# A change to a kernel

A Trainium2 kernel in Tile. Each change is traced through the code before it is run; then its result is given, and at the end why.

## The inputs

From the reference program:

~~~python
D_MODEL = 1024
BATCH = 1
SEQ = 512
DEPTH = 2
CHUNK = 64
N_MIXERS = 2
N_CONV_LAYERS = (DEPTH + 1) // 2
N_SSD_LAYERS = DEPTH // 2
N_MOD = 6
EPS = 1e-6
SC_WIDTH = 3
M_EXPAND = 2
M_D_INNER = M_EXPAND * D_MODEL
M_HEAD_DIM = 64
M_N_HEADS = M_D_INNER // M_HEAD_DIM
M_N_GROUPS = 8
M_HEADS_PER_GROUP = M_N_HEADS // M_N_GROUPS
M_D_STATE = 128
M_CONV_WIDTH = 4
M_CONV_DIM = M_D_INNER + 2 * M_N_GROUPS * M_D_STATE
M_IN_DIM = M_D_INNER + M_CONV_DIM + M_N_HEADS
SSD_CHUNK = CHUNK
D_FF = -(-8 * D_MODEL // (3 * 256)) * 256
DEPTH_2 = 1
HEAD_DIM = 64
A_HEADS = 8
A_KV_HEADS = 2
A_WINDOW = 128
B_HEADS = 8
B_KV_GROUPS = 2
CMP_BLOCK = 32
CMP_STRIDE = 16
CMP_HIDDEN = 256
SLC_BLOCK = 64
SLC_TOPK = 16
NSA_WINDOW = 512
NUM_BUCKETS = 32
MAX_DISTANCE = 128
D_FF_2 = 2816
CONV_WIDTH = 3
Q_BLOCK = 128
NEG = -1e30
BIG = 1e30
A_Q_DIM = A_HEADS * HEAD_DIM
A_KV_DIM = A_KV_HEADS * HEAD_DIM
B_Q_DIM = B_HEADS * HEAD_DIM
B_KV_DIM = B_KV_GROUPS * HEAD_DIM
def setup_inputs(seed=0):
    out = dict(first_inputs(seed))
    for name, value in second_inputs(seed + 1).items():
        if name != "x":
            out[name + "_2"] = value
    return out
def setup_inputs(seed=0):
    import zlib
    import numpy as np
    out = dict(_drawn_inputs(seed))
    spreads = {}
    factors = {'m_conv_b': 7.031,
     'm_d': 3.149,
     'm_norm_g': 8.0,
     'norm_mix_2': 8.0,
     'attn_sinks_2': 64.0,
     'cmp_pos_k_2': 8.0,
     'cmp_pos_v_2': 11.042,
     'norm_ffn_2': 4.268,
     'conv_b_2': 8.0}
    for name, (base, spread) in spreads.items():
        noise = np.random.default_rng([zlib.crc32(name.encode()), seed]).standard_normal(out[name].shape)
        drawn = base * np.exp(spread * noise) if base else spread * noise
        out[name] = __import__('jax').numpy.asarray(drawn.astype(out[name].dtype))
    for name, factor in factors.items():
        out[name] = (out[name] * factor).astype(out[name].dtype)
    return out
~~~

## The kernel

This version passes the check below. Parts that the changes do not touch are left out, as marked.

~~~python
import math
from contextlib import ExitStack
import numpy as np
import concourse.bass as bass
import concourse.tile as tile
from concourse import mybir
from concourse._compat import with_exitstack
from concourse.masks import make_identity
import concourse._compat as _compat
def _warn_once_fixed(msg, *args, **kwargs):
    pass
_compat.warn_once_per_call_stack = _warn_once_fixed
# ... lines 13 to 22 left out
OP = mybir.AluOpType
# ... lines 24 to 26 left out
T = 512
FF = 2816
KD = 8
KF = 22
def dram(ap, off, pat):
    return bass.AP(tensor=ap.tensor, offset=ap.offset + off, ap=pat)
class WeightStream:
    def __init__(self, nc, pool, raw_bufs, split_bufs):
        self.nc, self.pool = nc, pool
        self.rb, self.sb = raw_bufs, split_bufs
        self.items, self.subs = [], []
        self.loaded = self.split = self.used = 0
    def add(self, loads, shape, subs):
        self.items.append({"loads": loads, "shape": shape, "raw": None})
        for s in subs:
            self.subs.append((len(self.items) - 1, s))
    def add_in(self, w, cols, kd=KD, group=128):
        n = sum(c for _, c in cols)
        row = w.shape[-1]
        loads, o = [], 0
        for c0, c in cols:
            loads.append(((slice(None), slice(o, o + c)), dram(w, c0, [[row, 128], [128 * row, kd], [1, c]])))
            o += c
        subs = [(slice(None), slice(j, min(j + group, n))) for j in range(0, n, group)]
        self.add(loads, [kd, n], subs)
    def add_out(self, w, half, k0, nk):
        row = w.shape[-1]
        src = dram(w, k0 * 128 * row + half * 512, [[row, 128], [128 * row, nk], [1, 512]])
        subs = [(slice(j, min(j + 2, nk)), slice(None)) for j in range(0, nk, 2)]
        self.add([((slice(None), slice(None)), src)], [nk, 512], subs)
    def _load(self, upto):
        while self.loaded < min(upto + 1, len(self.items)):
            it = self.items[self.loaded]
            a, b = it["shape"]
            raw = self.pool.tile([128, 2048], F32, name="wraw", bufs=self.rb)
# ... lines 62 to 65 left out
    def _split(self, upto):
        while self.split < min(upto + 1, len(self.subs)):
# ... lines 68 to 71 left out
            h = self.pool.tile([128, 1024], F32R, name="wh", bufs=self.sb)
            l = self.pool.tile([128, 1024], F32R, name="wl", bufs=self.sb)
            h = h[:, :a * b].rearrange("p (a b) -> p a b", b=b)
            l = l[:, :a * b].rearrange("p (a b) -> p a b", b=b)
            self.nc.scalar.activation(h, raw, AF.Copy)
            self.nc.vector.tensor_tensor(l, raw, h.bitcast(F32), OP.subtract)
# ... lines 78 to 84 left out
    def get(self, ahead=None):
        k = self.used
        self.used += 1
        self._split(k + (self.sb - 1 if ahead is None else ahead))
        return self.subs[k][1]
@with_exitstack
def kernel_body(ctx: ExitStack, tc: tile.TileContext, I, out, stop=None):
    nc = tc.nc
    pe, act, dve, pool, sync = nc.tensor, nc.scalar, nc.vector, nc.gpsimd, nc.sync
    const = ctx.enter_context(tc.tile_pool(name="const", bufs=1))
    wpool = ctx.enter_context(tc.tile_pool(name="wpool", bufs=3))
    keep = ctx.enter_context(tc.tile_pool(name="keep", bufs=1))
    phase = {}
    dpool = ctx.enter_context(tc.tile_pool(name="dpool", bufs=1, space=bass.MemoryType.DRAM))
    ctx.enter_context(tc.manual_schedule())
    ws = WeightStream(nc, wpool, 2, 4)
    def ps(name="ps"):
        return phase["psum"][1].tile([128, 512], F32, name=name, bufs=phase["banks"][name])
    def open_pool(key, name, **kw):
        st = ExitStack()
        phase[key] = (st, st.enter_context(tc.tile_pool(name=name, bufs=1, **kw)))
# ... lines 106 to 110 left out
    def close_pool(key):
        phase.pop(key)[0].close()
    def work(shape, name, bufs=1, dt=F32):
        return phase["work"][1].tile(shape, dt, name=name, bufs=bufs)
    def hidden():
        return phase["hid"][1].tile([128, T], F32, name="hid", bufs=phase["nhid"])
    def tmp(name="t512", bufs=None, n=512, dt=F32):
        return work([128, n], name, bufs or phase.get("ntmp", 4), dt)
    def col(name="c1", bufs=8, n=1):
        return keep.tile([128, n], F32, name=name, bufs=bufs)
    open_psum("psum0", ps=5, py=2, pf=1)
    ident = const.tile([128, 128], F32, name="ident")
    make_identity(nc, ident)
    ones = const.tile([128, 128], F32, name="ones")
    nc.gpsimd.memset(ones, 1.0)
    def plan():
        def outw(w, nk):
            for half in range(2):
                for k in range(0, nk, 4):
                    ws.add_out(w, half, k, min(4, nk - k))
        for j in range(4):
            for g in (1, 2, 0):
                ws.add_in(I["a_w_in"], [(g * D + j * 256, 256)])
        outw(I["a_w_out"], 8)
        for j in range(0, KF // 2):
            ws.add_in(I["f_w_in"][0], [(j * 256, 256)])
            ws.add_in(I["f_w_in"][0], [(FF + j * 256, 256)])
        outw(I["f_w_out"][0], KF)
        ws.add_in(I["m_w_in"][0], [(6144, 32)])
        for g in range(8):
            ws.add_in(I["m_w_in"][0], [(2048 + 256 * g, 256)])
            ws.add_in(I["m_w_in"][0], [(4096 + 128 * g, 128), (5120 + 128 * g, 128)])
            ws.add_in(I["m_w_in"][0], [(256 * g, 256)])
        outw(I["m_w_out"][0], 16)
        for j in range(0, KF // 2):
            ws.add_in(I["f_w_in"][1], [(j * 256, 256)])
# ... lines 147 to 163 stand in the diff
            ws.add_in(I["w_up_a_2"][0], [(512 * h, 512)], kd=4, group=256)
        for c0 in range(3096, 4120, 256):
            ws.add_in(w2, [(c0, 256)])
        for h in range(2):
            ws.add_in(I["w_up_b_2"][0], [(512 * h, 512)], kd=4, group=256)
        outw(I["w_out_2"], 8)
        w2 = I["w_ffn_in_2"][0]
        for j in range(0, KF // 2):
            ws.add_in(w2, [(j * 256, 256)])
            ws.add_in(w2, [(FF + j * 256, 256)])
        outw(I["w_ffn_out_2"], KF)
    plan()
    def columns(src, rows, name, where=const):
        dst = where.tile([128, rows], F32, name=name)
        r0 = 0
        while r0 < rows:
            n = min(128, rows - r0)
            t = tmp(n=128, name="tcol", bufs=2)
            pool.dma_start(t[:n], dram(src, r0 * 128, [[128, n], [1, 128]]))
            p = ps()
            pe.transpose(p[:, :n], t[:n], ident[:n, :n])
            dve.tensor_copy(dst[:, r0:r0 + n], p[:, :n])
# ... lines 186 to 190 left out
    sync.dma_start(t8, dram(I["c"], 0, [[128, 8], [1, 128]]))
    p0 = ps()
    pe.transpose(p0[:, :8], t8, ident[:8, :8])
# ... lines 194 to 196 left out
    def ada_load(p, kt, bufs=1):
        t = work([128, 2048], "big", bufs)
        (sync if p == 0 else pool).dma_start(t, dram(I["ada_w"], kt * 128 * 12288 + p * 2048, [[12288, 128], [1, 2048]]))
        return t
    def ada_step(p, kt, raw):
        if kt == 0:
            ada_begin(p)
            ada_ps[p] = ps("py")
        for q in range(4):
            pe.matmul(ada_ps[p][32 * q:32 * q + 32, :], c_col[:, kt:kt + 1].to_broadcast([128, 32]),
                      raw[:, q * 512:(q + 1) * 512], start=(kt == 0), stop=(kt == 7),
                      tile_position=(0, 32 * q))
    class Ada:
        def __init__(self, pieces, bufs):
            self.todo = [(p, kt) for p in pieces for kt in range(8)]
            self.bufs, self.ready = bufs, []
            for _ in range(bufs):
                self.load()
        def load(self):
            n = len(self.ready)
            if n < len(self.todo):
                self.ready.append(ada_load(*self.todo[n], self.bufs))
        def step(self):
            if self.todo:
                p, kt = self.todo.pop(0)
                ada_step(p, kt, self.ready.pop(0))
# ... lines 223 to 226 left out
    def ada_begin(p):
        b, g = (work([128, 512], "yg", 4) for _ in range(2))
        one = col("ones_sel", 2)
# ... lines 230 to 233 left out
        for q in range(4):
            n = 2 * p + q // 2
            i, s, k = n // 6, (n // 3) % 2, n % 3
            sync.dma_start(b[32 * q:32 * q + 1, :], dram(I["ada_b"], (4 * p + q) * 512, [[512, 1], [1, 512]]))
            if k:
                sync.dma_start(g[32 * q:32 * q + 1, :],
                               dram(I["norm_g"], (4 * i + 2 * s + k - 1) * D + (q % 2) * 512, [[512, 1], [1, 512]]))
            if k == 1:
                pool.memset(one[32 * q:32 * q + 32], 1.0)
    def ada_end(p):
        b, g, one = ada_in.pop(p)
        o = work([128, 512], "yg", 4)
        dve.tensor_tensor(o, ada_ps.pop(p), b, OP.add)
        dve.scalar_tensor_tensor(o, o, one, g, op0=OP.add, op1=OP.mult)
# ... lines 248 to 250 left out
    def row(name, n):
        t = work([128, D], name)
        pool.dma_start(t, dram(mod[0:1, 0:1], n * D, [[0, 128], [1, D]]))
        return t
    def bcast(name, src, off, n=D):
        t = work([128, n], name)
        pool.dma_start(t, dram(src, off, [[0, 128], [1, n]]))
        return t
    x = []
    saved = dpool.tile([T, D], F32, name="saved")
    def open_x(name, src):
        open_pool("x", name, side="right")
        x[:] = [phase["x"][1].tile([128, D + 1], F32, name=f"x{b}") for b in range(4)]
        for b in range(4):
            pool.memset(x[b][:, D:], 32.0 * math.sqrt(EPS))
            sync.dma_start(x[b][:, :D], dram(src, b * 128 * D, [[D, 128], [1, D]]))
# ... lines 267 to 271 left out
    def rsqrt(v, n=1):
        y = col(f"r{n}", 4, n)
        pool.tensor_tensor(y, v, mhalf[:, :n], OP.pow)
        return y
    def mean_square(src, n, name="ms"):
        m = col(name, 6)
        junk = work([128, D + 1], "junk", 1, BF16)
        act.activation(junk[:, :n], src, AF.Square, scale=1.0 / 32.0, accum_out=m)
        return m
    class Split:
        def __init__(self):
            self.h = [keep.tile([128, 4, T], F32R, name=f"xh{i}") for i in range(2)]
            self.l = [keep.tile([128, 4, T], F32R, name=f"xl{i}") for i in range(2)]
            self.first = []
# ... lines 286 to 304 left out
        dve.tensor_scalar(d, ident, r, None, op0=OP.mult)
# ... lines 306 to 330 left out
    def gemm_in(X, w, p, n=128, nk=KD, o=0):
        wh, wl = w
# ... lines 333 to 338 left out
    def gemm_half(X, w, p, n, half):
        wh, wl = w
# ... lines 341 to 346 left out
    class First:
        def __init__(self, X, ns):
            self.X, self.ns, self.w, self.p = X, ns, [], []
# ... lines 350 to 355 left out
        def end(self):
# ... lines 357 to 366 left out
        return gemm_in(X, ws.get(), ps(), n=n)
    TAIL = 4
    def gemm_out(hid, nk, half_done, tail_done):
        for half in range(2):
            banks = [ps(t) for t in (("py", "py", "pf", "ps") if half else ("ps",) * 4)]
            parts = {}
# ... lines 373 to 402 left out
    def sublayer_out(hid, nk, G, A, B, first=None, gain=None, save=False):
# ... lines 404 to 501 left out
    def swiglu(X, fill=None):
# ... lines 503 to 520 left out
    def ssd(X):
        wp = phase["work"][1]
        G, R, P = 8, 4, 64
# ... lines 524 to 540 left out
        S = [128, 4, 32]
# ... lines 542 to 636 left out
        def turn_b(g):
# ... lines 638 to 641 left out
            bt = d["bt"] = work([128, 384], "bt")
# ... lines 643 to 656 left out
        def part3(g):
            d = st[g]
            hs = slice(4 * g, 4 * g + 4)
# ... lines 660 to 678 left out
            p = ps("py")
# ... lines 680 to 704 left out
        def part6(g):
            d = st.pop(g)
            p = ps()
            for c in range(4):
                pe.matmul(p[:, cut(c)], d["r"][:, c:c + 1].to_broadcast([128, 128]), ident, start=True, stop=True)
            for j in range(2):
                h = hidden()
                f = 2 * g + j
                dve.scalar_tensor_tensor(h, d[f"z{j}"], mnorm[:, f:f + 1], p, op0=OP.mult, op1=OP.mult)
                hid.append(h)
# ... lines 715 to 757 left out
    def bias_tables():
# ... lines 759 to 764 left out
        pool.dma_start(last, dram(I["rel_bias_table_2"], 31 * 16 + 8, [[0, 32], [1, 8]]))
        dve.tensor_tensor(tab[:32, 8:], tab[:32, 8:], last, OP.subtract)
        for k in range(2):
            p = ps("pf")
            pe.matmul(p[:8, :384], tab[:, 8 * k:8 * k + 8], oh[:, 1024 + 512 * k:1024 + 512 * k + 384], start=True, stop=True)
            r = work([8, 384], "brow8", 2)
            act.activation(r, p[:8, :384], AF.Copy)
            pool.dma_start(bias_row[8 * k:8 * k + 8, :], r)
        pool.dma_start(bias_rep, dram(bias_row[0:1, 0:1], 0, [[0, 128], [384, 16], [1, 384]]))
        for s0 in range(0, 55, 28):
            p = ps("pf")
# ... lines 776 to 779 left out
            act.activation(cmp_bias[:, :, s0:s0 + n].rearrange("p h s -> p s h"),
                           p[:, :8 * n].rearrange("p (s h) -> p s h", h=8), AF.Copy)
    def attention(X):
        att = phase["att"][1]
        yB = att.tile([128, 4, T], F32, name="yB")
        def near_bias(k):
            t = work([128, 8, 256], "bias")
            pool.dma_start(t, dram(bias_rep[0:1, 0:1, 0:1], 127 + 8 * k * 384, [[16 * 384 - 1, 128], [384, 8], [1, 256]]))
# ... lines 788 to 790 left out
        pool.dma_start(sink, dram(I["attn_sinks_2"], 0, [[0, 128], [1, 8]]))
        nsink = work([128, 8], "nsink")
        pool.tensor_scalar(nsink, sink, -1.0, None, op0=OP.mult)
# ... lines 794 to 797 left out
        pool.affine_select(late, late, pattern=[[0, 1]], compare_op=OP.is_ge, fill=0.0, base=-31, channel_multiplier=1)
        w2k = work([128, 2, 128], "w2k")
        w2v = work([128, 2, 64], "w2v")
        for e in range(2):
            pool.dma_start(w2k[:, :, 64 * e:64 * e + 64], dram(I["cmp_w2_k_2"], 0, [[64, 128], [64 * 128, 2], [1, 64]]))
        pool.dma_start(w2v, dram(I["cmp_w2_v_2"], 0, [[64, 128], [64 * 128, 2], [1, 64]]))
        val = {}
        def halves(e):
            return slice(64 * e, 64 * e + 64), slice(64 - 64 * e, 128 - 64 * e)
        def q_stack(p, g):
            r = []
            a, b = halves(g)
            for e in range(2):
                t = work([128, T], "qs", 8, F32R)
                o = halves(e)[0]
                act.activation(t[a], p[o], AF.Copy, scale=0.125)
                dve.scalar_tensor_tensor(t[b], p[o], 0.125, t[a].bitcast(F32), op0=OP.mult, op1=OP.subtract)
                r.append(t)
            return r
        def k_stack(p, n):
            l = work([128, T], f"kl{n}", 1, F32R)
            r = []
            for g in range(2):
                h = work([128, T], f"kh{n}", 2, F32R)
                a, b = halves(g)
                act.activation(h[a], p[a], AF.Copy)
                act.activation(h[b], p[a], AF.Copy)
                dve.tensor_tensor(l[a], p[a], h[a].bitcast(F32), OP.subtract)
                r.append((h, l))
            return r
        def qk(out, q, k, g, keys):
            a = halves(g)[0]
            pe.matmul(out, q, k[0][:, keys], start=True, stop=False)
            pe.matmul(out, q[a], k[1][a, keys], start=False, stop=True)
        def v_copy(p):
            t = tmp()
            act.activation(t, p, AF.Copy)
            return t
        def v_stack(t, n):
            q = ps()
            for c in range(4):
                pe.transpose(q[:, 128 * c:128 * c + 128], t[:, 128 * c:128 * c + 128], ident)
            v = work([128, 2, 4, 128], f"v{n}", 1, F32R)
            q4 = q.rearrange("p (c g e) -> p g c e", c=4, g=2)
            for g in range(2):
                act.activation(v[:, g, :, :64], q4[:, g], AF.Copy)
# ... lines 844 to 850 stand in the diff
                pe.matmul(p[:n], a, X.H(kt), start=(kt == 0), stop=False)
                pe.matmul(p[:n], a, X.L(kt), start=False, stop=False)
# ... lines 853 to 916 stand in the diff
                        pe.matmul(p[:32, 64 * g:64 * g + 64], hT[:, 64 * j + 32 * g:64 * j + 32 * g + 32], w2v[:, j, :],
                                  start=(j == 0), stop=(j == 1))
# ... lines 919 to 925 stand in the diff
                self.pairs = pairs
            def H(self, kt):
                return self.pairs[kt // 2][0][:, kt % 2, :]
            def L(self, kt):
                return self.pairs[kt // 2][1][:, kt % 2, :]
        def fillers():
            b = []
# ... lines 933 to 981 stand in the diff
            for h in range(2):
                a = []
                for _ in range(4):
                    yield from gemm_steps(b)
                    t = att.tile([128, T], F32, name="ga", bufs=8)
                    act.activation(t, b.pop(), AF.Tanh, scale=0.5)
                    a.append(t)
                for i in range(4):
                    if i % 2 == 0:
                        w = ws.get()
                    yield from gemm_steps(b, X=YA, nk=4, w=w, o=128 * (i % 2))
                    dve.scalar_tensor_tensor(a[i], a[i], 1.0, b.pop(), op0=OP.add, op1=OP.mult)
                ga.extend(a)
            for i in range(8):
                yield from gemm_steps(b)
                if i % 2 == 0:
                    t = att.tile([128, 2, T], F32R, name="ya", bufs=4).bitcast(F32)
                act.activation(t[:, i % 2], b.pop(), AF.Tanh, scale=0.5)
# ... lines 1000 to 1014 stand in the diff
                self.nk = {"a": 256 if qb else 128, "c": 32}.get(kind, 128 * (qb + 1))
                self.nb = max(1, self.nk // 128)
                self.per = min(4, 512 // self.nk)
                self.hs = slice(4 * g, 4 * g + 4)
# ... lines 1019 to 1024 stand in the diff
                    q = val["qA"]
                else:
                    drain(f"qB{g}")
                    q = val[f"qB{g}"]
                    if "b" not in bias:
                        bias["b"] = near_bias(1)
                q = [t[:, 128 * qb:128 * qb + 128] for t in (q[4 * g:4 * g + 4] if kind == "a" else q)]
                p = ps()
                if i == 0:
                    n = self.n = col("m4", 4, 4)
                    self.mf = col("mf", 2, 4) if nk > 256 else None
                n = self.n
                if kind == "c":
                    drain("kc")
                    k = val["kc"]
                    for r in range(4):
                        qk(p[:, 32 * r:32 * r + 32], q[r], k[g], g, slice(0, 32))
                    P = work([128, 4, 32], "Pc", 2)
                    self.P = P
                    s0 = 24 - 8 * qb
                    pool.memset(P[:, :, 31:], -1e30)
                    dve.tensor_tensor(P[:, :, :31], p[:, :128].rearrange("p (r c) -> p r c", r=4)[:, :, :31],
                                      cmp_bias[:, self.hs, s0:s0 + 31], OP.add)
                    dve.tensor_reduce(n, P, axis=mybir.AxisListType.X, op=OP.max)
                    dve.tensor_tensor(P, P, n[:, :, None].to_broadcast([128, 4, 32]), OP.subtract)
                    return
                key = {"a": "kA", "s": "ks", "w": "kw"}[kind]
                drain(key)
                ks = val[key][g]
                bt = bias["a" if kind == "a" else "b"]
                near = min(nk, 256)
                far = nk - near
                k0 = (qb + 1) * 128 - nk
                for r in range(self.per * i, self.per * i + self.per):
                    o = p[:, (r % self.per) * nk:(r % self.per) * nk + nk]
                    qk(o, q[r], ks, g, slice(k0, k0 + nk))
                Pi = work([128, T], "P", 8)
# ... lines 1062 to 1088 stand in the diff
                if kind == "c":
                    dve.tensor_reduce(z, self.P, axis=mybir.AxisListType.X, op=OP.add)
                if kind == "a":
                    dve.tensor_tensor(z, z, self.e, OP.add)
                dve.reciprocal(z, z)
                if kind != "a":
                    drain("gates")
                    dve.tensor_tensor(z, z, val["gates"][:, self.qb, "csw".index(kind), self.hs], OP.mult)
                if kind == "c" and self.qb == 0:
                    dve.tensor_scalar(z, z, late, None, op0=OP.mult)
                d = self.d = work([128, 4, 128], "wdiag", 1)
                dve.tensor_tensor(d, ident[:, None, :].to_broadcast([128, 4, 128]), z[:, :, None].to_broadcast([128, 4, 128]),
                                  OP.mult)
            def turn(self, c):
                n = min(128, self.nk)
                p = ps()
                for r in range(4):
                    P = self.P[:, r, :] if self.kind == "c" else self.P[r]
                    pe.matmul(p[:n, 128 * r:128 * r + 128], P[:, n * c:n * c + n], self.d[:, r, :], start=True, stop=True)
                h = work([128, T], "pth", 2, F32R)
                l = work([128, T], "ptl", 2, F32R)
                act.activation(h[:n], p[:n], AF.Copy)
                dve.tensor_tensor(l[:n], p[:n], h[:n].bitcast(F32), OP.subtract)
                self.t[c] = h[:n], l[:n]
            def values(self, c):
                kind, g, qb, nb = self.kind, self.g, self.qb, self.nb
                key = {"a": "vA", "c": "vc", "s": "vs", "w": "vw"}[kind]
                drain(key)
                if kind in "ac" and c == 0:
                    Y[0] = ps("py")
                kb0 = qb + 1 - nb if kind == "a" else 0
                v = val[key][:, g, :] if kind == "c" else val[key][:, g, kb0 + c, :]
                h, l = self.t.pop(c)
                pe.matmul(Y[0], v, h, start=(kind in "ac" and c == 0), stop=False)
                pe.matmul(Y[0], v, l, start=False, stop=(kind in "aw" and c == nb - 1))
                if kind in "aw" and c == nb - 1:
                    return self.collect, Y[0]
            def collect(self, Yb):
                g, qb = self.g, self.qb
                t = tmp()
                act.activation(t[:64], Yb[64:], AF.Copy)
                cols = slice(128 * qb, 128 * qb + 128)
                y = work([128, 2, 128], "s") if self.kind == "a" else yB[:, 2 * g:2 * g + 2, cols]
                for e in range(2):
                    dve.tensor_tensor(y[64 * e:64 * e + 64], Yb[:64].rearrange("p (f e t) -> p f e t", f=2, e=2)[:, :, e],
                                      t[:64].rearrange("p (f e t) -> p f e t", f=2, e=2)[:, :, e], OP.add)
                if self.kind == "a":
                    if qb == 0:
                        yA.append([att.tile([128, 2, T], F32R, name="ya", bufs=4) for _ in range(2)])
                    h, l = yA[g]
                    act.activation(h[:, :, cols], y, AF.Copy)
                    dve.tensor_tensor(l[:, :, cols], y, h[:, :, cols].bitcast(F32), OP.subtract)
                    done["Y"] += 1
        Y = [None]
        val["qA"] = []
        for _ in range(4):
            val["qA"] += q_stack(gx(X), len(val["qA"]) // 4)
        val["kA"] = k_stack(gx(X), 0)
        t = v_copy(gx(X))
        open_psum("psum1", ps=4, py=2, pf=2)
        units = [Unit("a", g, qb) for g in range(2) for qb in range(4)]
        units += [Unit(k, g, qb) for g in range(2) for qb in range(4) for k in "csw"]
        pieces = [(u, c) for u in units for c in range(u.nb)]
        due, tasks, first = {}, {}, 0
        for u in units:
            due[first - 3] = due.get(first - 3, []) + [u]
            first += u.nb
        slot = None
        for d in sorted(due, reverse=True):
            for u in reversed(due[d]):
                for i in reversed(range(u.banks)):
                    slot = d if slot is None or d < slot else slot
# ... lines 1161 to 1177 stand in the diff
                    done["S"] += 1
            if i == -3:
# ... lines 1180 to 1191 stand in the diff
    PER_SLOT = 2
    def pace(i):
        return 6 if i < 14 else 4
    class Split4:
        def __init__(self, y, name):
            self.h = work([128, 4, T], name + "h", 1, F32R)
            self.l = work([128, 4, T], name + "l", 1, F32R)
            act.activation(self.h, y, AF.Copy)
            dve.tensor_tensor(self.l, y, self.h.bitcast(F32), OP.subtract)
        def H(self, kt):
            return self.h[:, kt, :]
        def L(self, kt):
            return self.l[:, kt, :]
    def merge(yB, ga, gb):
        YB = Split4(yB, "yb")
        hid = []
        for k in range(8):
            if k % 2 == 0:
                w = ws.get()
            p = gemm_in(YB, w, ps(), nk=4, o=128 * (k % 2))
            h = hidden()
            dve.scalar_tensor_tensor(h, gb[k], 1.0, p, op0=OP.add, op1=OP.mult)
            dve.tensor_tensor(h, h, ga[k], OP.add)
            hid.append(h)
# ... lines 1216 to 1218 left out
    ws._load(ws.rb - 1)
    params = iter((
# ... lines 1221 to 1226 left out
        lambda: columns(I["cmp_pos_k_2"], 16, "pos_k"),
        lambda: columns(I["cmp_pos_v_2"], 16, "pos_v"),
# ... lines 1229 to 1232 left out
    for kt in range(8):
        ada_step(0, kt, raws[kt])
        cols.append(next(params)())
    aconv, mconv, mconvb, mnorm, cw2, cb2, pos_k, pos_v = cols
    o = ada_end(0)
    A = []
    for q in (2, 3):
        p = ps()
        pe.matmul(p, ones[32 * q:32 * q + 1, :], o[32 * q:32 * q + 1, :], start=True, stop=True)
        A.append(p)
# ... lines 1243 to 1250 left out
    for b in range(4):
        if b < 2:
            tp[b] = turn(b, dg[b], B, X, "py")
# ... lines 1254 to 1267 left out
    def fill_a(k):
        for _ in range(4 * (k + 1) // 3 - 4 * k // 3):
            ada.step()
    for j in range(0, 8, 2):
        k = 3 * (j // 2)
        cs = []
        for _ in range(2):
            p = gx(X)
            t = tmp()
            act.activation(t, p, AF.Copy)
            cs.append(t)
        fill_a(k)
        ys = []
        for i in range(2):
            p = gx(X)
            u = tmp()
            dve.tensor_tensor(u, cs[i], p, OP.mult)
            f = j + i
            ys.append(conv(u, [aconv[:, 8 * k + f:8 * k + f + 1] for k in range(3)], 0.0))
        fill_a(k + 1)
        for i in range(2):
            p = gx(X)
            h = hidden()
            dve.tensor_tensor(h, ys[i], p, OP.mult)
            hid.append(h)
# ... lines 1293 to 1307 left out
    open_pool("work", "w2")
# ... lines 1309 to 1329 left out
    att = attention(X)
# ... lines 1331 to 1391 left out
~~~

## The check

Each version is built for the chip and then run in the instruction-level simulator with its race detector on. The run must end, and the outputs must be finite and agree with the reference within bounds. A version can fail by a data race, a semaphore race, a deadlock, NaN or inf, wrong values, a read of memory that it has not written, or a refusal by the build. The simulator fills memory that was never written with NaN and refuses most reads of bytes that still belong to an earlier tile. Tile gives a tile its slot at its first write; tiles of one tag take their slots in the order in which the code first writes them, while other ready work may be reordered; a deadlock over slots is found when the kernel is built.

## Change 1, to the kernel above

~~~diff
--- before.py
+++ after.py
@@ -147,17 +147,22 @@
             ws.add_in(I["f_w_in"][1], [(FF + j * 256, 256)])
         outw(I["f_w_out"][1], KF)
         w2 = I["w_in_2"][0]
+        def cmp_w1(w, i):
+            ws.add([((slice(None), slice(None)), dram(w, i * 512 * 256, [[256, 128], [128 * 256, 4], [1, 256]]))],
+                   [4, 256], [(slice(None), slice(None))])
+        def w1_stages():
+            for i in range(4):
+                yield lambda: cmp_w1(I["cmp_w1_k_2"], i)
+                yield lambda: cmp_w1(I["cmp_w1_v_2"], i)
         for c0 in (0, 256, 512, 1280):
             ws.add_in(w2, [(c0, 256)])
-        for w in (I["cmp_w1_k_2"], I["cmp_w1_v_2"]):
-            for k in range(0, 16, 8):
-                ws.add([((slice(None), slice(None)), dram(w, k * 128 * 256, [[256, 128], [128 * 256, 8], [1, 256]]))],
-                       [8, 256], [(slice(0, 4), slice(None)), (slice(4, 8), slice(None))])
-        for c0 in (768, 1536):
-            ws.add_in(w2, [(c0, 256)])
-        ws.add_in(w2, [(2048, 24)])
-        for c0 in (1792, 1024):
-            ws.add_in(w2, [(c0, 256)])
+        stages = w1_stages()
+        for c0, n in ((1536, 128), (1664, 128), (2048, 24), (768, 128)):
+            next(stages)()
+            ws.add_in(w2, [(c0, n)])
+            next(stages)()
+        for c0, n in ((896, 128), (1792, 256), (1024, 256)):
+            ws.add_in(w2, [(c0, n)])
         for h in range(2):
             for c0 in (2072, 2328):
                 ws.add_in(w2, [(512 * h + c0, 256)])
@@ -844,7 +849,7 @@
                 dve.tensor_tensor(v[:, g, :, 64:], q4[:, g], v[:, g, :, :64].bitcast(F32), OP.subtract)
             return v
         def gemm_steps(out, n=128, X=X, nk=KD, w=None, o=0):
-            wh, wl = w or ws.get()
+            wh, wl = w or ws.get(2)
             p = ps("pf")
             for kt in range(nk):
                 a, b = wh[:, kt, o:o + n], wl[:, kt, o:o + n]
@@ -853,64 +858,69 @@
                 pe.matmul(p[:n], b, X.H(kt), start=False, stop=(kt == nk - 1))
                 yield
             out.append(p)
-        def compress_steps(z, pos, key):
-            parts = {}
-            def prepare(s):
-                blk = work([128, 4, 2, 32], "blk")
-                bh = work([128, 4, 64], "blkh", 1, F32R)
-                bl = work([128, 4, 64], "blkl", 1, F32R)
+        class Compress:
+            def __init__(self, z, pos, key):
+                self.z, self.pos, self.key = z, pos, key
+                t = att.tile([128, T], F32, name="ga", bufs=8)
+                u = att.tile([128, T], F32, name="ga", bufs=8)
+                self.blk = t[:, :256]
+                self.h, self.l = u[:, :256].bitcast(F32R), u[:, 256:].bitcast(F32R)
+                self.prepare(0)
+            def prepare(self, s):
+                blk = self.blk.rearrange("p (m g c) -> p m g c", m=4, g=2)
                 pool.memset(blk[:, :, :, 31:], 0.0)
                 for g in range(2):
-                    a = z[g][:, 8 * s:8 * s + 8]
+                    a = self.z[g][:, 8 * s:8 * s + 8]
                     a = bass.AP(tensor=a.tensor, offset=a.offset, ap=[list(a.ap[0]), [2, 4], [16, 31]])
-                    dve.tensor_tensor(blk[:, :, g, :31], a, pos[:, 4 * s:4 * s + 4, None].to_broadcast([128, 4, 31]), OP.add)
-                b2 = blk.rearrange("p m g c -> p m (g c)")
-                act.activation(bh, b2, AF.Copy)
-                dve.tensor_tensor(bl, b2, bh.bitcast(F32), OP.subtract)
-                parts[s] = bh, bl
-            prepare(0)
-            yield
-            p = ps("pf")
-            for s in range(4):
-                wh, wl = ws.get()
-                bh, bl = parts[s]
+                    dve.tensor_tensor(blk[:, :, g, :31], a, self.pos[:, 4 * s:4 * s + 4, None].to_broadcast([128, 4, 31]),
+                                      OP.add)
+                act.activation(self.h, self.blk, AF.Copy)
+                dve.tensor_tensor(self.l, self.blk, self.h.bitcast(F32), OP.subtract)
+            def stage(self, s):
+                wh, wl = ws.get(2)
+                if s == 0:
+                    self.p = ps("py")
+                p = self.p[:64, :256]
                 for j in range(4):
-                    k = 4 * s + j
-                    pe.matmul(p[:64, :256], bh[:, j, :], wh[:, j, :], start=(k == 0), stop=False)
-                    pe.matmul(p[:64, :256], bl[:, j, :], wh[:, j, :], start=False, stop=False)
-                    pe.matmul(p[:64, :256], bh[:, j, :], wl[:, j, :], start=False, stop=(k == 15))
+                    c = slice(64 * j, 64 * j + 64)
+                    pe.matmul(p, self.h[:, c], wh[:, j, :], start=(s == 0 and j == 0), stop=False)
+                    pe.matmul(p, self.l[:, c], wh[:, j, :], start=False, stop=False)
+                    pe.matmul(p, self.h[:, c], wl[:, j, :], start=False, stop=(s == 3 and j == 3))
                 if s < 3:
-                    prepare(s + 1)
-                yield
-            h = work([128, 256], "blk")[:64]
-            u = work([128, 4, 64], "blkl", 1, F32R).bitcast(F32).rearrange("p a b -> p (a b)")[:64]
-            act.activation(h, p[:64, :256], AF.Copy)
-            act.activation(u, p[:64, :256], AF.Square)
-            dve.tensor_scalar(u, u, 0.044715, 1.0, op0=OP.mult, op1=OP.add)
-            dve.tensor_tensor(u, u, h, OP.mult)
-            act.activation(u, u, AF.Tanh, scale=math.sqrt(2 / math.pi))
-            dve.scalar_tensor_tensor(h, u, 1.0, h, op0=OP.add, op1=OP.mult)
-            yield "next"
-            p = ps("pf")
-            for j in range(2):
-                pe.transpose(p[:, 64 * j:64 * j + 64], h[:, 128 * j:128 * j + 128], ident[:64, :64])
-            hT = work([128, 4, 64], "blkh", 1, F32R).bitcast(F32).rearrange("p a b -> p (a b)")
-            act.activation(hT[:, :128], p[:, :128], AF.Copy, scale=0.5)
-            yield "next"
-            p = ps("pf")
-            if key == "kc":
+                    self.prepare(s + 1)
+                else:
+                    self.gelu(p)
+                    later(2, self.hidden)
+            def gelu(self, p):
+                h, u = self.blk[:64], self.h.bitcast(F32)[:64]
+                act.activation(h, p, AF.Copy)
+                act.activation(u, p, AF.Square)
+                dve.tensor_scalar(u, u, 0.044715, 1.0, op0=OP.mult, op1=OP.add)
+                dve.tensor_tensor(u, u, h, OP.mult)
+                act.activation(u, u, AF.Tanh, scale=math.sqrt(2 / math.pi))
+                dve.scalar_tensor_tensor(h, u, 1.0, h, op0=OP.add, op1=OP.mult)
+            def hidden(self):
+                p = ps()
                 for j in range(2):
-                    pe.matmul(p[:, :64], w2k[:, j, :], hT[:, 64 * j:64 * j + 64], start=(j == 0), stop=(j == 1))
-                l = work([128, 64], "kcl", 1, F32R)
-                r = []
-                for g in range(2):
-                    h = work([128, 32], f"kch{g}", 1, F32R)
-                    c = slice(32 * g, 32 * g + 32)
-                    act.activation(h, p[:, c], AF.Copy)
-                    dve.tensor_tensor(l[:, c], p[:, c], h.bitcast(F32), OP.subtract)
-                    r.append((h, l[:, c]))
-                val[key] = r
-            else:
+                    pe.transpose(p[:, 64 * j:64 * j + 64], self.blk[:64, 128 * j:128 * j + 128], ident[:64, :64])
+                self.hT = self.l.bitcast(F32)[:, :128]
+                act.activation(self.hT, p[:, :128], AF.Copy, scale=0.5)
+                later(2, self.out)
+            def out(self):
+                p, hT = ps(), self.hT
+                if self.key == "kc":
+                    for j in range(2):
+                        pe.matmul(p[:, :64], w2k[:, j, :], hT[:, 64 * j:64 * j + 64], start=(j == 0), stop=(j == 1))
+                    l = work([128, 64], "kcl", 1, F32R)
+                    r = []
+                    for g in range(2):
+                        h = work([128, 32], f"kch{g}", 1, F32R)
+                        c = slice(32 * g, 32 * g + 32)
+                        act.activation(h, p[:, c], AF.Copy)
+                        dve.tensor_tensor(l[:, c], p[:, c], h.bitcast(F32), OP.subtract)
+                        r.append((h, l[:, c]))
+                    val["kc"] = r
+                    return
                 vc = work([32, 2, 128], "vc", 1, F32R)
                 for g in range(2):
                     for j in range(2):
@@ -919,7 +929,7 @@
                 pv = p[:32, :128].rearrange("p (g e) -> p g e", g=2)
                 act.activation(vc[:, :, :64], pv, AF.Copy)
                 dve.tensor_tensor(vc[:, :, 64:], pv, vc[:, :, :64].bitcast(F32), OP.subtract)
-                val[key] = vc
+                val["vc"] = vc
         ga, gb, yA = [], [], []
         class Parts:
             def __init__(self, pairs):
@@ -933,49 +943,66 @@
             def wait(key, n):
                 while done[key] < n:
                     yield "unit"
-            for key in ("kc", "vc"):
+            cmp = []
+            for key, pos in (("kc", pos_k), ("vc", pos_v)):
                 yield from gemm_steps(b)
                 p = b.pop()
-                z = val["z" + key] = []
+                z = []
                 for g in range(2):
                     t = att.tile([128, T], F32, name="ga", bufs=8)
                     a = halves(g)[0]
                     act.activation(t[:64], p[a], AF.Copy)
                     dve.tensor_copy(t[64:, :T - 1], p[a, 1:])
                     z.append(t)
-            yield from compress_steps(val["zkc"], pos_k, "kc")
-            yield from compress_steps(val["zvc"], pos_v, "vc")
+                cmp.append(Compress(z, pos, key))
+            def k_sel():
+                yield from gemm_steps(b)
+                val["ks"] = k_stack(b.pop(), 1)
+            def v_sel():
+                yield from gemm_steps(b)
+                t = v_copy(b.pop())
+                later(3, lambda: val.__setitem__("vs", v_stack(t, 1)))
+            def gate():
+                yield from gemm_steps(b, 24)
+                t = tmp()
+                act.activation(t[:24], b.pop()[:24], AF.Tanh, scale=0.5)
+                def turned():
+                    p = ps()
+                    for c in range(4):
+                        pe.transpose(p[:, 24 * c:24 * c + 24], t[:24, 128 * c:128 * c + 128], ident[:24, :24])
+                    gates = work([128, 4, 3, 8], "gates")
+                    dve.tensor_scalar(gates, p[:, :96].rearrange("p (c h b) -> p c b h", c=4, h=8), 1.0, 0.5,
+                                      op0=OP.add, op1=OP.mult)
+                    val["gates"] = gates
+                later(3, turned)
             def queries(g):
                 r = []
                 for _ in range(2):
                     yield from gemm_steps(b)
                     r += q_stack(b.pop(), g)
                 val[f"qB{g}"] = r
-            yield from wait("S", 4)
-            yield from queries(0)
-            yield from gemm_steps(b)
-            val["ks"] = k_stack(b.pop(), 1)
-            yield from gemm_steps(b)
-            t = v_copy(b.pop())
-            yield from gemm_steps(b, 24)
-            val["vs"] = v_stack(t, 1)
-            t = tmp()
-            act.activation(t[:24], b.pop()[:24], AF.Tanh, scale=0.5)
-            yield "next"
-            p = ps("pf")
-            for c in range(4):
-                pe.transpose(p[:, 24 * c:24 * c + 24], t[:24, 128 * c:128 * c + 128], ident[:24, :24])
-            gates = work([128, 4, 3, 8], "gates")
-            dve.tensor_scalar(gates, p[:, :96].rearrange("p (c h b) -> p c b h", c=4, h=8), 1.0, 0.5, op0=OP.add, op1=OP.mult)
-            val["gates"] = gates
+            def products():
+                yield from k_sel()
+                yield from v_sel()
+                yield from gate()
+                yield from wait("S", 4)
+                yield from queries(0)
+            rest = products()
+            for s in range(4):
+                for c in cmp:
+                    yield c.stage(s)
+                    for _ in range(4):
+                        while (r := next(rest)) == "unit":
+                            yield r
+                        yield
+            yield from rest
             yield from wait("S", 8)
             yield from gemm_steps(b)
             val["kw"] = k_stack(b.pop(), 0)
             yield from gemm_steps(b)
             yield from wait("V", 14)
             t = v_copy(b.pop())
-            yield "next"
-            val["vw"] = v_stack(t, 0)
+            later(3, lambda: val.__setitem__("vw", v_stack(t, 0)))
             yield from queries(1)
             yield from wait("Y", 8)
             YA = Parts(yA)
@@ -1000,15 +1027,24 @@
                 gb.append(t[:, i % 2])
         done = {"S": 0, "V": 0, "Y": 0}
         fill = fillers()
+        soon = []
+        def later(n, f):
+            soon.append([n, f])
+        def tick():
+            r = next(fill, "end")
+            if r != "unit":
+                for e in list(soon):
+                    e[0] -= 1
+                    if e[0] < 0:
+                        soon.remove(e)
+                        e[1]()
+            return r
         def pump(n):
-            while n > 0:
-                r = next(fill, "end")
-                if r in ("unit", "end"):
-                    return
+            while n > 0 and tick() not in ("unit", "end"):
                 n -= 1
         def drain(key):
             while key not in val:
-                assert next(fill) != "unit"
+                assert tick() != "unit"
         class Unit:
             def __init__(self, kind, g, qb):
                 self.kind, self.g, self.qb = kind, g, qb
@@ -1019,6 +1055,7 @@
                 self.P = [None] * 4
                 self.t = {}
                 self.banks = 4 // self.per
+                self.z = None
             def scores(self, i):
                 g, qb, nk, kind = self.g, self.qb, self.nk, self.kind
                 if kind == "a":
@@ -1062,27 +1099,32 @@
                 for r in range(self.per * i, self.per * i + self.per):
                     P = self.P[r] = Pi[:, (r % self.per) * nk:(r % self.per) * nk + nk]
                     o = p[:, (r % self.per) * nk:(r % self.per) * nk + nk]
-                    dve.tensor_tensor_reduce(P[:, far:nk], o[:, far:], bt[:, 4 * g + r, 256 - near:], scale=-1.0,
-                                             scalar=3e38, op0=OP.add, op1=OP.min, accum_out=n[:, r:r + 1])
                     if far:
                         dve.tensor_tensor_reduce(P[:, :far], o[:, :far], zero.to_broadcast([128, far]), scale=-1.0,
                                                  scalar=3e38, op0=OP.add, op1=OP.min, accum_out=self.mf[:, r:r + 1])
-            def exps(self):
+                    dve.tensor_tensor_reduce(P[:, far:nk], o[:, far:], bt[:, 4 * g + r, 256 - near:], scale=-1.0,
+                                             scalar=self.mf[:, r:r + 1] if far else 3e38, op0=OP.add, op1=OP.min,
+                                             accum_out=n[:, r:r + 1])
+            def exps(self, i):
                 kind, n, nk = self.kind, self.n, self.nk
-                z = self.z = col("z4", 4, 4)
+                if i == 0:
+                    self.z = col("z4", 4, 4)
+                z = self.z
                 if kind == "c":
                     act.activation(self.P, self.P, AF.Exp)
                     return
-                if self.mf is not None:
-                    dve.tensor_tensor(n, n, self.mf, OP.min)
+                mine = slice(self.per * i, self.per * i + self.per)
                 if kind == "a":
-                    dve.tensor_tensor(n, n, nsink[:, self.hs], OP.min)
-                for r in range(4):
+                    s = nsink[:, self.hs][:, mine]
+                    dve.tensor_tensor(n[:, mine], n[:, mine], s, OP.min)
+                for r in range(self.per * i, self.per * i + self.per):
                     act.activation(self.P[r], self.P[r], AF.Exp, bias=n[:, r:r + 1], scale=-1.0,
                                    accum_out=z[:, r:r + 1])
                 if kind == "a":
-                    e = self.e = col("e4", 2, 4)
-                    dve.tensor_tensor(e, n, nsink[:, self.hs], OP.subtract)
+                    if i == 0:
+                        self.e = col("e4", 3, 4)
+                    e = self.e[:, mine]
+                    dve.tensor_tensor(e, n[:, mine], s, OP.subtract)
                     act.activation(e, e, AF.Exp)
             def weights(self):
                 z, kind = self.z, self.kind
@@ -1161,17 +1203,17 @@
                     while len(tasks.get(slot, [])) >= PER_SLOT and slot > -3:
                         slot -= 1
                     tasks.setdefault(slot, []).insert(0, (u, i))
-        later = None
+        out = None
         for i in range(-3, len(pieces)):
             if i + 1 in range(len(pieces)):
                 pieces[i + 1][0].turn(pieces[i + 1][1])
-            if later:
-                later[0](later[1])
-                later = None
+            for u in due.get(i - 1, []):
+                u.weights()
+            if out:
+                out[0](out[1])
+                out = None
             n = pace(i)
             pump(n // 2)
-            for u in due.get(i - 1, []):
-                u.weights()
             for u, k in tasks.get(i, []):
                 u.scores(k)
                 if k == u.banks - 1:
@@ -1180,12 +1222,12 @@
                 val["vA"] = v_stack(t, 0)
             pump(n - n // 2)
             if i >= 0:
-                later = pieces[i][0].values(pieces[i][1])
+                out = pieces[i][0].values(pieces[i][1])
                 done["V"] += 1
-            for u in due.get(i, []):
-                u.exps()
-        later[0](later[1])
-        while next(fill, "end") != "end":
+            for u, k in tasks.get(i, []):
+                u.exps(k)
+        out[0](out[1])
+        while tick() != "end":
             pass
         open_psum("psum2", ps=5, py=2, pf=1)
         return yB, ga, gb
~~~

### Trace

1. Hunks in order.
- `plan`: `cmp_w1` items become [4,256], one sub each, k and v interleaved with the `w2` columns; stream order changes.
- `gemm_steps`: `ws.get(2)`, look-ahead 2 instead of 3.
- `Compress`: scratch moves from `blk/blkh/blkl` to two more `ga` tiles each (bufs=8); the accumulator moves from `pf` to `py`; `hidden` and `out` use `ps` through `later`.
- `fillers`: compress stages interleave with `products()`; `v_stack` and the gate transpose are deferred.
- `later/tick/pump/drain`: countdown callbacks.
- `scores`: `mf` seeds the near reduce; `exps(i)` runs per bank; `e4` gets 3 slots.
- Main loop: `weights` moves before `collect` and the first pump; `exps` follows `tasks`.

2. Does the plan order match the gets? Plan: 0,256,512 (6 subs: qA, kA, vA), 1280 (kc, vc), then k0, 1536, v0, k1, 1664, v1, k2, 2048, v2, k3, 768, v3, 896, 1792, 1024. `gemm_steps` gets at its first `next` and yields 8 times; each stage is followed by 4 nexts. Gets: k0, `k_sel` (4 yields), v0 (4 more), k1, `v_sel`, v1, k2, `gate`, v2, k3, first query gemm, v3, then 896, kw, vw, `queries(1)`. The two lists agree entry for entry, and item i covers rows 512i to 512i+511, the k-tiles 4s+j.

3. Do the `wh/wl` slots (bufs=4) cycle? With ahead 2, `get(k)` writes sub k+2 into the slot of sub k-2. At the get of v0 (index 2) sub 4 takes the slot of k0, whose matmuls are all written. The half-used 1536 sub (index 1) is displaced by sub 5, split at the get of k1, after its eighth step. `ahead=2` closes this.

4. When do the fillers run? The a units give pieces 0..6 (g0: nb 1,2,2,2) and 7..13 (g1); `due` keys are -3,-2,0,2,4,5,7,9, then 11 for c(g0,qb0). `pace` is 6 per trip for i<14, split 3+3, so trip i ends at tick 6(i+4). Ticks 1-8 are the kc gemm, 9-16 the vc gemm, tick 17 is stage 0 of kc (trip -1). Each stage takes 5 ticks: vc stage 0 at 22 (trip 0, second pump), kc stage 3 at 47 (trip 4), vc stage 3 at 52 (trip 5, second pump). `wait("S", 4)` is met at tick 48; the g0 units finish scoring by trip 2, so no "unit" pause delays it.

5. Are there enough `py` slots? `open_psum("psum1", ps=4, py=2, pf=2)` gives two. The same tag serves `Y[0] = ps("py")` in `values`. First writes in code order:
- kc accumulator, trip -1: slot one. Its last readers are in `gelu`, tick 47.
- vc accumulator, trip 0 second pump, written before `values(0)`: slot two. Its last readers are in `gelu`, tick 52.
- `Y[0]` for unit a(g0,qb0), end of trip 0: a third live `py` tile, with no slot free until the kc `gelu` reads.
Three tiles are live against two slots. That alone is a wait; a deadlock needs a cycle.

6. Does the kc accumulator's release depend on the blocked `Y[0]`? Tile may reorder other ready work, so the cycle is traced through slots only.
- The blocked `values(0)` matmuls are the readers of `pth/ptl` number 0 (`work(..., "pth", 2)`). `turn(1)` takes the second slot in trip 0; `turn(2)` in trip 1 needs the first. Its `ps()` bank stays held, since its reader `act.activation(h[:n], p[:n])` cannot write. `values(1)` needs another `py` tile, so it is blocked too.
- `turn(3)` (trip 2), `turn(4)` (trip 3) and `turn(5)` (trip 4 start) each take a `ps` bank whose copy to `pth` is blocked. That makes four held banks of `ps=4` by trip 4, before tick 47.
- The kc stages themselves use no `ps` tile; they need weights subs and `prepare`.

7. Do the weights for kc stage 3 depend on `ps`? Sub k3 is index 9 and takes the slot of v1 (index 5); v1's matmuls need sub 5, in the slot of 1536, freed by the `k_sel` gemm in `pf`. Sub 7 (gate) takes sub 3's slot, sub 6 (k2) takes v0's. These gemms need only `pf` banks up to index 5: `k_sel` reuses the kc gemm's bank, freed by the z copies. No `ps` tile lies on this chain. By slots alone the kc group can finish ahead of the blocked work, if the scheduler is free to hoist it.

8. Is it free? The kernel enters `tc.manual_schedule()`; the Trainium skill does not say what that does, and the name points to instructions kept in written order per engine. The Trainium skill, PSUM — Partial Sum Buffer, states that matmuls start and complete in program order. In written order the `values(0)` matmul stands on PE ahead of kc stages 1-3, which produce the data that `gelu` reads to release the slot: a direct cycle. The passing version held no `py` tile across trips other than `Y`, and `collect` released each `Y` one trip later.

9. With free ordering, the ACT and DVE side is checked as well. `prepare(s+1)` writes `self.h/self.l` in an existing tile and needs no slot. `gelu` also writes existing tiles. So the cycle of step 8 rests on order being kept; with full reordering kc finishes, `Y[0]` takes its slot, and the run goes on.

10. `ga` slots: kc takes z0, z1, t, u, vc four more: 8 of 8. The eight later `ga` tiles come after `wait("Y", 8)`, when `prepare`, `hidden` and `out` have made the last reads of all of them. The count fits exactly.

11. The mixed-dtype tile: `u` is allocated F32 and written through `bitcast(F32R)` views as matmul operands; the passing code allocates such operands as F32R and bitcasts the other way. A builder check on this is not visible in the printed lines. `gelu` writes `self.h` rows 0-63, `hT` takes `self.l[:, :128]`, `blk` is fully written by the memset of column 31 and the two adds; each read has its writer.

12. Softmax change: `mf[:, r]` is written by the far reduce, then seeds the near minimum, which equals the removed `min(n, mf)`. A pointer as `scalar` of `tensor_tensor_reduce` is new; pointer scalars do not count as a second PSUM input. `exps(k)` runs in the trip of its `scores(k)`, no later than `due`, and `weights` one trip after reads all four columns of `z` and `e`.

13. Weighing. The new third live `py` tile is the main finding: `values(0)` asks for a bank that only later-written PE work can free, and under a manual schedule the build is expected to report the cycle. A refusal over the F32R views or the pointer seed is possible but unsupported by any printed line. A pass needs free reordering of PE work. The forecast is a deadlock over the `py` slots, found at build.

Verdict before the run: it deadlocks (chance of passing: 14 in 100).

### Result

The version deadlocked.

~~~text
DeadlockException: Deadlock detected!
Tile py_11620 (needed by I-11621, InstMatmult from kernel.py::1164) is waiting for a slot of tag 'py' (without tag= or offset=, a tile's tag is its name) of pool 'psum1' (bufs=2); all of that tag's slots are held by py_11527, py_11596.
Tile wraw_11667 (needed by I-11668, InstDMACopy from kernel.py::64) is waiting for a slot of tag 'wraw' (without tag= or offset=, a tile's tag is its name) of pool 'wpool' (bufs=2); all of that tag's slots are held by wraw_11549, wraw_11594.
If the tiles on a line above must be live at the same time, raise bufs= for their tag or give some of them another tag.
  line 1430, in kernel: with _tile.TileContext(nc) as tc:
~~~

## Trying a fix

Steps 5 and 8 found it: py_11527 and py_11596 fit the kc and vc accumulators, py_11620 the first Y[0], against bufs=2; the wraw line likely follows from that stall. A third py bank is needed; ps can give one, since each bank's readers are written immediately after it.

~~~diff
--- before.py
+++ after.py
@@ -1188,5 +1188,5 @@
         val["kA"] = k_stack(gx(X), 0)
         t = v_copy(gx(X))
-        open_psum("psum1", ps=4, py=2, pf=2)
+        open_psum("psum1", ps=3, py=3, pf=2)
         units = [Unit("a", g, qb) for g in range(2) for qb in range(4)]
         units += [Unit(k, g, qb) for g in range(2) for qb in range(4) for k in "csw"]
~~~

Two py slots hold the accumulators; the third carries Y, whose collect is written before the next unit's values, so one is enough. The total stays at eight banks. Three ps banks should close no cycle, because turn, scores, v_stack, hidden and out write their readers at once. The wraw stall should go with the py one. The remaining risk is a fault the deadlock hid, such as the F32R views in ga tiles or the pointer seed. Chance of passing: 77 in 100.

The patched version was refused by the build.

~~~text
DOES NOT COMPILE: [INTERNAL_ERROR] [NCC_INLA001] Unhandled exception with message: === BIR verification failed ===
Reason: Instruction output is consumed by FP32r matmult I-11528 but is not rounded to FP32r
Instruction: I-11947
Opcode: Activation
Instruction Source: (Activation: I-11947)Source Kernel "kernel:"File "kernel.py",line 897
Output index: 0
Argument AP:
Access Pattern: [[512,64],[1,256]]
Offset: 0
Memory Location: {ga_11429}@SB<0,121824>(128x2048)#Internal DebugInfo: <ga_11429||[128, 512]>
[cut]
~~~

### A second try, on top of the first

The first fault is gone: the three py banks passed scheduling, and the build now shows a fault that the deadlock hid. FP32r matmult I-11528 reads ga_11429, and I-11947, an activation over [[512,64],[1,256]] at offset 0, writes the same tile without rounding; the rest is cut. That fits the Square in gelu: `h, u = self.blk[:64], self.h.bitcast(F32)[:64]` puts F32 scratch over self.h, which stage has used as an F32R operand. The two later writes of u by the vector engine and the Tanh do the same, and self.hT writes plain F32 over self.l. The old code took fresh tiles for both. A repair has to keep plain F32 results out of the operand tile. Columns 256 to 511 of the tile that holds blk are unused, so they can hold u and then hT without a ninth ga slot.

~~~diff
--- before.py
+++ after.py
@@ -864,5 +864,5 @@
                 t = att.tile([128, T], F32, name="ga", bufs=8)
                 u = att.tile([128, T], F32, name="ga", bufs=8)
-                self.blk = t[:, :256]
+                self.blk, self.u = t[:, :256], t[:, 256:]
                 self.h, self.l = u[:, :256].bitcast(F32R), u[:, 256:].bitcast(F32R)
                 self.prepare(0)
@@ -893,5 +893,5 @@
                     later(2, self.hidden)
             def gelu(self, p):
-                h, u = self.blk[:64], self.h.bitcast(F32)[:64]
+                h, u = self.blk[:64], self.u[:64]
                 act.activation(h, p, AF.Copy)
                 act.activation(u, p, AF.Square)
@@ -904,5 +904,5 @@
                 for j in range(2):
                     pe.transpose(p[:, 64 * j:64 * j + 64], self.blk[:64, 128 * j:128 * j + 128], ident[:64, :64])
-                self.hT = self.l.bitcast(F32)[:, :128]
+                self.hT = self.u[:, :128]
                 act.activation(self.hT, p[:, :128], AF.Copy, scale=0.5)
                 later(2, self.out)
~~~

After the patch, prepare alone writes the operand tile, and it does so through F32R views. The scratch tile is read only by F32 instructions. hT overwrites u after the last read of u, and Tile orders the two; the eight ga slots stay as counted. The verifier may still reject another instruction, such as the pointer seed in scores, and the simulator has not yet run. A pass is the likelier outcome. Chance of passing: 80 in 100.

The patched version passed the check.

The run confirms both patches together: the patched version schedules, builds and agrees with the reference, though it was not run on a chip. It cures both faults for the check and keeps the interleaved stages. It gives up one `ps` bank during attention. No run tested the `gelu` and `hT` edits apart from each other. The first try's forecast omits `turned`, which also takes a `ps` bank and writes its reader at once. Its reading of the `wraw` stall was a guess, partly over left-out lines.

## Why change 1 failed

The first rule comes from the message: tiles of one tag that are live together may not outnumber `bufs`. That PE work keeps its written order is inferred from the deadlock. Before the change the accumulator sat in `pf`, and `py` served only `Y` during attention.

The second rule comes from the build's refusal: the result of an activation or of vector arithmetic, as in `gelu`, in a tile that an FP32r matmul consumes has to be rounded to FP32r. It applied here although `gelu` writes its scratch after the matmuls that read `self.h`, so a later write in program order was not exempt. Before the change, `u` and `hT` each took a new tile from `work`, under an operand's tag and, with one buffer, in the same slot. `self.h.bitcast(F32)` and `self.l.bitcast(F32)` made the scratch part of the operand's own tile. The spare columns beside `blk` lie in a tile that no FP32r matmul reads. The refused output also overlaps the bytes that the matmul reads, so the runs do not show whether a plain F32 write to other columns of an operand tile would be refused.

On a chip. The build stops while the instructions are being ordered, so no program exists and nothing reaches a chip.

The trace in hindsight. Steps 5 and 8 decided the first fault; their ticks recount as written.

Step 8 rested on a guess from the name `tc.manual_schedule()`. The deadlock settles steps 7 and 9: the kc stages were not hoisted past the blocked matmul.

Step 11 looked at the right tile, and a refusal did come. The trace asked whether F32R views of an F32 tile are allowed. The patched version keeps those views and passes. What was refused was the plain F32 output of `gelu` into the operand tile, which step 11 listed only as a read with its writer. Step 13 weighed a refusal only over the F32R views or the pointer seed, and missed the F32 view `self.h.bitcast(F32)[:64]`.

The patched version also keeps the pointer seed `self.mf[:, r:r + 1]` of step 12, and the check accepts it.

To carry over. When a long-lived PSUM accumulator moves to a tag that other code also allocates, or two accumulation groups become interleaved, count the live tiles of that tag at each first write against its `bufs`. If the count exceeds `bufs`, check whether the releasing read depends on matmuls written after the waiting one. When scratch moves into an existing tile, check each write to that tile against the dtype in which matmuls consume it, later writes included.
